# A change to a kernel

A Trainium2 kernel in raw Bass. Each change is traced through the code before it is run; then its result is given, and at the end why.

## The inputs

From the reference program:

~~~python
D_MODEL = 1024
BATCH = 1
SEQ = 2048
DEPTH = 1
DEC_BATCH = 8
DEC_SEQ = 1
PAST_LEN = 16384
PAGE_SIZE = 128
MIX_W = D_MODEL
H_A = D_MODEL // 256
DK = 128
DV = 128
W_A = H_A * DV
QKV_DIM = 2 * H_A * DK + H_A * DV
CONV_W = 4
DN_CHUNK = 64
W_B = MIX_W - W_A
H_B = 4
DH_B = W_B // H_B
GM_CHUNK = 128
D_FF = 4 * D_MODEL
OFF_G = QKV_DIM
OFF_A = OFF_G + W_A
OFF_B = OFF_A + H_A
OFF_U = OFF_B + H_A
OFF_V = OFF_U + W_B
PROJ_DIM = OFF_V + W_B
EPS = 1e-6
kernel_name = "hymba_gdn_gmlp_decode_step"
_drawn_inputs = setup_inputs
def setup_inputs(seed: int = 0) -> dict:
    key = jax.random.key(seed)
    ks = jax.random.split(key, 20)
    f32 = jnp.float32
    def nrm(k, shape, scale):
        return jax.random.normal(k, shape, f32) * scale
    dt = jnp.exp(jax.random.uniform(ks[8], (DEPTH, H_A), f32, math.log(1e-3), math.log(1e-1)))
    return {
        'x_prompt': nrm(ks[0], (BATCH, SEQ, D_MODEL), 1.0),
        'x_sample': nrm(ks[1], (DEC_BATCH, DEC_SEQ, D_MODEL), 1.0),
        'state_delta': nrm(ks[2], (DEPTH, DEC_BATCH, H_A, DK, DV), 0.05),
        'state_conv': nrm(ks[3], (DEPTH, DEC_BATCH, CONV_W - 1, QKV_DIM), 1.0),
        'norm_mix_g': 1.0 + nrm(ks[4], (DEPTH, D_MODEL), 0.05),
        'w_in': nrm(ks[5], (DEPTH, D_MODEL, PROJ_DIM), D_MODEL ** -0.5),
        'conv_w': nrm(ks[6], (DEPTH, CONV_W, QKV_DIM), CONV_W ** -0.5),
        'A_log': jnp.log(jax.random.uniform(ks[7], (DEPTH, H_A), f32, 1.0, 16.0)),
        'dt_bias': dt + jnp.log(-jnp.expm1(-dt)),
        'o_norm_g': 1.0 + nrm(ks[9], (DEPTH, DV), 0.05),
        'v_norm_g': 1.0 + nrm(ks[10], (DEPTH, W_B), 0.05),
        'w_s': nrm(ks[11], (DEPTH, H_B, GM_CHUNK, GM_CHUNK), GM_CHUNK ** -0.5),
        'b_s': 1.0 + nrm(ks[12], (DEPTH, H_B, GM_CHUNK), 0.1),
        'w_o': nrm(ks[13], (DEPTH, MIX_W, D_MODEL), MIX_W ** -0.5),
        'norm_ffn_g': 1.0 + nrm(ks[14], (DEPTH, D_MODEL), 0.05),
        'w_up': nrm(ks[15], (DEPTH, D_MODEL, D_FF), D_MODEL ** -0.5),
        'w_down': nrm(ks[16], (DEPTH, D_FF, D_MODEL), D_FF ** -0.5),
        'norm_f_g': 1.0 + nrm(ks[17], (D_MODEL,), 0.05),
    }
def setup_inputs(seed=0):
    import zlib
    import numpy as np
    out = dict(_drawn_inputs(seed))
    spreads = {}
    factors = {'o_norm_g': 3.177}
    for name, (base, spread) in spreads.items():
        noise = np.random.default_rng([zlib.crc32(name.encode()), seed]).standard_normal(out[name].shape)
        drawn = base * np.exp(spread * noise) if base else spread * noise
        out[name] = __import__('jax').numpy.asarray(drawn.astype(out[name].dtype))
    for name, factor in factors.items():
        out[name] = (out[name] * factor).astype(out[name].dtype)
    return out
~~~

## The kernel

This version passes the check below. Parts that the changes do not touch are left out, as marked.

~~~python
from contextlib import ExitStack
import concourse.bass as bass
from concourse import mybir
F32 = mybir.dt.float32
F32R = mybir.dt.float32r
I32 = mybir.dt.int32
ALU = mybir.AluOpType
ACT = mybir.ActivationFunctionType
AX = mybir.AxisListType
P = 128
D = 1024
KT = D // P
T = 2048
NCH = T // P
NS = 8
TW = T + NS
H = 4
DK = 128
HW = H * DK
QKV = 3 * HW
# ... lines 21 to 23 left out
NCONV = QKV // P
# ... lines 25 to 32 left out
def heads(ap, n=H):
    return ap.rearrange("p (h d) -> p h d", h=n)
# ... lines 35 to 38 left out
def wait(eng, sem, value):
    if isinstance(value, int) and value <= 0:
        return
    eng.wait_ge(sem, value)
class Own:
    def __init__(self, sem):
        self.sem, self.n = sem, 0
# ... lines 46 to 51 left out
def rsqrt(eng, sem, base, r, m, tmp, fused=False):
# ... lines 53 to 70 left out
    rsqrt(dve, sem, base, r, m, tmp, fused=True)
# ... lines 72 to 86 left out
    def scales(self, eng, pair, col, n=2, r=P):
# ... lines 88 to 92 left out
    def scaled(self, eng, pair, col, out, src, gain, r=P):
        eng.wait_ge(self.refined, (pair + 1) * RSQRT_STEPS)
        return eng.scalar_tensor_tensor(out=out, in0=src, scalar=self.rs[0:r, col:col + 1], in1=gain[0:r, :],
                                        op0=ALU.mult, op1=ALU.mult)
class Norm(Stats):
    def __init__(self, c, st, tag, gain, junk, xn, hi, lo, bank, two_banks):
        super().__init__(c, st, tag, junk)
        self.gain, self.xn, self.hi, self.lo, self.bank, self.two_banks = gain, xn, hi, lo, bank, two_banks
        self.xn_made, self.turned, self.hi_made, self.lo_made = (c.sem(tag + n) for n in
# ... lines 102 to 104 left out
    def turn(self, pe, m, k, r=P):
        pe.wait_ge(self.xn_made, m + 1)
        for half in range(2):
# ... lines 108 to 112 left out
            last.then_inc(self.turned, 1)
    def cut_hi(self, act, m, k, cols, r=P):
        for half in range(2):
            act.wait_ge(self.turned, m * 2 + half + 1)
            act.activation(self.hi[:, 4 * half:4 * half + 4, cols], heads(self.bank(k, half)[:, 0:4 * r]),
                           ACT.Copy).then_inc(self.hi_made, 1)
    def cut_lo(self, dve, m, k, cols, r=P):
        for half in range(2):
            dve.wait_ge(self.hi_made, m * 2 + half + 1)
            dve.tensor_tensor(self.lo[:, 4 * half:4 * half + 4, cols], heads(self.bank(k, half)[:, 0:4 * r]),
                              self.hi[:, 4 * half:4 * half + 4, cols].bitcast(F32), ALU.subtract).then_inc(self.lo_made, 1)
# ... lines 124 to 150 left out
def softplus_gates(c, st, ab_tok, rows, cols, a_log, dtb, g, beta, tag):
    sb, sem = st.sb, c.sem
# ... lines 153 to 163 left out
    def dve(eng):
        bc = lambda ap: ap.unsqueeze(1).to_broadcast(shape)
# ... lines 166 to 174 left out
        own_d.did(eng, eng.tensor_tensor(x[:], x[:], bc(nea[:]), ALU.mult))
        eng.tensor_scalar(g, x[:], -1.0, None, ALU.mult).then_inc(g_made, 1)
    return act, dve, g_made
NB5 = 5
# ... lines 179 to 184 stand in the diff
LAST_KEYS = 17
ROWS = [*range(8), None, *range(8, 16)]
NORM_GROUPS = [[0, 1], [2, 3], [4, 5], [6, 7], [8], [9, 10], [11, 12], [13, 14], [15, 16]]
# ... lines 188 to 193 left out
def steps_at():
    total = sum((HALF - 1 - j) * j for j in range(1, HALF - 1))
    tiles = range(LAST_KEYS + 1, NT)
    out, done, j = {t: [] for t in tiles}, 0, 1
    for n, t in enumerate(tiles):
        while j < HALF - 1 and (done < total * (n + 1) / len(tiles) or t == NT - 1):
            out[t].append(j)
            done += (HALF - 1 - j) * j
# ... lines 202 to 204 left out
def gates(c, io, st, bank, const_made):
    nc, sem = c.nc, c.sem
    al = st.sb("al_b", [P, H])
    dtb = st.sb("dtb_b", [P, H])
    ab_turned, sums, sums_copied, loaded = sem("ab_turned"), sem("sums"), sem("sums_copied"), sem("al_loaded")
# ... lines 210 to 221 left out
    def sp(eng, step):
        if step == 1:
            eng.dma_start(al[:], io["A_log"][0:1, :].to_broadcast([P, H])).then_inc(loaded, 16)
            eng.dma_start(dtb[:], io["dt_bias"][0:1, :].to_broadcast([P, H])).then_inc(loaded, 16)
        else:
            eng.wait_ge(gT_made, 1)
            eng.dma_start(io["g_dram"], gT[:]).then_inc(g_stored, 16)
# ... lines 229 to 242 left out
    def act(eng, step):
        if step == 1:
            eng.wait_ge(loaded, 32)
# ... lines 246 to 253 left out
        else:
            eng.wait_ge(g_turned, 1)
            eng.activation(gT[:], bank[0][0:NCH * H, P:2 * P], ACT.Copy).then_inc(gT_made, 1)
    def dve(eng, step):
        if step == 1:
            eng.wait_ge(loaded, 32)
# ... lines 260 to 270 left out
class Keys:
    def __init__(self, c, io, room, bank, ga_exp):
        self.c, self.io, self.bank, self.ga_exp = c, io, bank, ga_exp
        tile = lambda n: room[:, n * HW:(n + 1) * HW]
        self.kt, self.em, self.nm = [tile(0), tile(1)], [tile(2), tile(3)], [tile(4), tile(5)]
        self.blk = room[:, 0:HALF * HALF].rearrange("p (i j) -> p i j", j=HALF)
        self.part = c.ab_room[:, 0:1024]
        names = """kt_loaded0 kt_loaded1 em_loaded0 em_loaded1 n_stored0 n_stored1 kk_ready dif_made sel_made e_made diag_made ss_made ms_made rsqrt alpha_made negb_made n_made
            blk_loaded tb_made tb_stored negg_made""".split()
# ... lines 280 to 282 left out
        self.nv = io["n_dram"].rearrange("(b h c) (i j) -> b c i h j", b=2, h=H, j=HALF)
        self.pv = io["p_dram"].rearrange("(f p) t -> p f t", p=P)
    def load(self, sp, n):
        s = self.s
        wait(sp, s["kk_ready"], n - 1)
        sp.dma_start(heads(self.kt[n % 2]), self.pv[:, H:2 * H, n * P:(n + 1) * P]).then_inc(s[f"kt_loaded{n % 2}"], 16)
        wait(sp, s["n_made"], n - 1)
        sp.dma_start(self.em[n % 2], self.io["g_dram"][n * H:(n + 1) * H, :].rearrange("(a h) i -> a (h i)", a=1)
                     .to_broadcast([P, HW])).then_inc(s[f"em_loaded{n % 2}"], 16)
    def store(self, sp, n):
        sp.wait_ge(self.s["n_made"], n + 1)
        nm, stored = heads(self.nm[n % 2]), self.s[f"n_stored{n % 2}"]
        for b in range(2):
            at = slice(b * HALF, (b + 1) * HALF)
            sp.dma_start(self.nv[b, n], nm[at, :, at]).then_inc(stored, 16)
        sp.dma_start(self.io["n21_dram"][n].rearrange("i (h j) -> i h j", h=H), nm[HALF:P, :, 0:HALF]).then_inc(stored, 16)
    def load_blocks(self, sp):
# ... lines 300 to 309 stand in the diff
        pool.tensor_tensor(heads(em), heads(em), along(self.c.ga[:, n, 2, :]), ALU.subtract).then_inc(s["dif_made"], 1)
        pool.wait_ge(s["dif_made"], n + 1)
        pool.affine_select(out=heads(em), in_=heads(em), compare_op=ALU.is_ge, fill=NEVER, base=-1,
                           pattern=[[0, H], [-1, P]], channel_multiplier=1).then_inc(s["sel_made"], 1)
# ... lines 314 to 316 left out
    def products(self, pe, n):
        pe.wait_ge(self.s[f"kt_loaded{n % 2}"], 16 * (n // 2 + 1))
        wait(pe, self.s["n_made"], n - 1)
        for h in range(H):
            k = head(self.kt[n % 2], h)
# ... lines 322 to 347 left out
        if n == NCH - 1:
            dve.tensor_tensor(c.negg[:], c.negb[:], c.ga[:, :, 3, :], ALU.mult).then_inc(s["negg_made"], 1)
    def eliminate(self, dve, j):
# ... lines 351 to 356 stand in the diff
        part = self.part[:, 0:rows * cols].rearrange("p (i j) -> p i j", j=cols)
# ... lines 358 to 365 stand in the diff
    sb = st.sb
    h_hi = sb("h_hi", [P, KT, TW], F32R)
    h_lo = sb("h_lo", [P, KT, TW], F32R)
    w_raw = sb("w_raw", [P, 2, KT, P])
    w_hi = [sb(f"w_hi{i}", [P, KT, P], F32R) for i in range(2)]
    w_lo = [sb(f"w_lo{i}", [P, KT, P], F32R) for i in range(2)]
    line = sb("line", [P, 3 + T])
    y = sb("y", [P, T])
    room = sb("room", [P, HALF * HALF])[:, :]
# ... lines 375 to 379 left out
    cw_rows = slice(32, 60)
# ... lines 381 to 386 left out
    turned, hi_made, lo_made = sem("n_turned"), sem("n_hi_made"), sem("n_lo_made")
# ... lines 388 to 391 left out
    p_ready = sem("p_ready")
# ... lines 393 to 401 left out
    keys = Keys(c, io, room, (psum[5], psum[6]), ga_exp)
# ... lines 403 to 416 left out
    with nc.Block() as block:
        @block.sync
        def _(eng):
# ... lines 420 to 427 left out
            eng.dma_start(gain, io["norm_mix_g"][0:1, :].to_broadcast([P, D])).then_inc(gain_loaded, 16)
# ... lines 429 to 439 left out
            for t in range(NT):
                eng.wait_ge(wlo_made, t + 1)
                if t + 2 < NT:
# ... lines 443 to 452 left out
                for n in KEYS_AT.get(t + 1, []):
                    if n == 0:
                        eng.wait_ge(y_stored, 16 * H)
                    keys.load(eng, n)
                for n in KEYS_AT.get(t, []):
# ... lines 458 to 464 stand in the diff
            identity(c, eng, const_made)
            for g, group in enumerate(NORM_GROUPS):
                cols, r = slice(group[0], group[-1] + 1), rows_of(group[0])
                eng.wait_ge(squared, group[-1] + 1)
# ... lines 469 to 472 left out
            for n in range(NCH):
                keys.decay(eng, n)
        @block.scalar
        def _(eng):
# ... lines 477 to 484 left out
            def cut_hi(i):
                r = rows_of(i)
                for half in range(2):
                    n = 2 * i + half
                    eng.wait_ge(turned, n + 1)
                    eng.activation(h_hi[:, 4 * half:4 * half + 4, cols_of(i)], heads(n_banks[n % 3][:, 0:4 * r]),
                                   ACT.Copy).then_inc(hi_made, 1)
            def split_hi(t):
# ... lines 493 to 495 left out
                else:
                    wait(eng, p_ready, (t - 2) * NB5)
                m = width(t)
                eng.activation(w_hi[t % 2][:, :, 0:m], w_raw[:, t % 2, :, 0:m], ACT.Copy).then_inc(whi_made, 1)
            def copy_ab(g):
                cols = blocks()[g][1]
                eng.wait_ge(ab_ready, g + 1)
                eng.activation(c.ab[:, cols], psum[7][0:2 * H, 0:cols.stop - cols.start], ACT.Copy).then_inc(ab_free, 1)
# ... lines 504 to 516 left out
            for t in range(1, NT):
# ... lines 518 to 526 left out
                for g, cols, bank in blocks():
                    eng.wait_ge(p_ready, (t - 1) * NB5 + g + 1)
# ... lines 529 to 543 left out
        def _(eng):
            def normalise(i):
                group = next(g for g, members in enumerate(NORM_GROUPS) if i in members)
                r = rows_of(i)
                eng.wait_ge(refined, (group + 1) * RSQRT_STEPS)
                eng.scalar_tensor_tensor(out=xn[0:r, i % 2, :], in0=source(i), scalar=rs[0:r, i:i + 1], in1=gain[0:r, :],
                                         op0=ALU.mult, op1=ALU.mult).then_inc(xn_made, 1)
            def cut_lo(i):
                r = rows_of(i)
                for half in range(2):
                    n = 2 * i + half
                    eng.wait_ge(hi_made, n + 1)
                    eng.tensor_tensor(h_lo[:, 4 * half:4 * half + 4, cols_of(i)], heads(n_banks[n % 3][:, 0:4 * r]),
                                      h_hi[:, 4 * half:4 * half + 4, cols_of(i)].bitcast(F32), ALU.subtract).then_inc(lo_made, 1)
            def split_lo(t):
                eng.wait_ge(whi_made, t + 1)
                m = width(t)
                eng.tensor_tensor(w_lo[t % 2][:, :, 0:m], w_raw[:, t % 2, :, 0:m], w_hi[t % 2][:, :, 0:m].bitcast(F32),
                                  ALU.subtract).then_inc(wlo_made, 1)
# ... lines 563 to 603 left out
        def _(eng):
            def turn(i):
                r = rows_of(i)
                eng.wait_ge(xn_made, i + 1)
                for half in range(2):
# ... lines 609 to 613 left out
                    last.then_inc(turned, 1)
            def product(t, g):
# ... lines 616 to 622 left out
                three_pass(eng, bank, [(w_hi[s][:, k, 0:m], w_lo[s][:, k, 0:m], h_hi[:, k, cols], h_lo[:, k, cols])
                                       for k in range(KT)]).then_inc(p_ready if t else ab_ready, 1)
# ... lines 625 to 638 left out
            for t in range(2, NT):
# ... lines 640 to 645 left out
                if t in (2, 3):
                    g_pe(eng, t)
                for n in KEYS_AT.get(t, []):
                    keys.products(eng, n)
# ... lines 650 to 662 stand in the diff
        eng.wait_ge(masked, 1)
        for h in range(H):
            last = eng.transpose(head(psum[3], h), ws[:, h, :], c.ident[:])
        last.then_inc(turned, 1)
# ... lines 667 to 682 stand in the diff
        return [sb(f"{name}{i}", list(shape), dt) for i in range(2)]
    kt, qt, qe, kd, gg, ut = (two(n) for n in ("kt", "qt", "qe", "kd", "gg", "ut"))
    vraw, graw, braw, av, qkm, vbn = (sb(n, [P, HW]) for n in ("vraw", "graw", "braw", "av", "qkm", "vbn"))
    junk, junk_q, vt, gt, gb, dif, emQ, eg = (sb(n, [P, HW]) for n in ("junk", "junk_q", "vt", "gt", "gb", "dif", "emQ", "eg"))
    U, R, w, oa, ob = (sb(n, [P, HW]) for n in ("U", "R", "w", "oa", "ob"))
    T64, N21 = two("T64", (P, H * HALF)), two("N21", (P, H * HALF))
    xs = sb("xs", [HALF, H * HALF])
    ssq, ss8, oss = sb("mx_ssq", [P, H]), sb("mx_ss8", [P, 1]), sb("mx_oss", [P, H])
# ... lines 691 to 700 stand in the diff
        qkm_made oa_part s_updated
        xs_made oTa_hi oTb_hi eg_made v_copied g_copied q_squared vb_squared kd_made e_made w_made o_squared
        oa_made dif_made sel_made ob_made qe_made gg_made""".split()
    s = {n: sem("m_" + n) for n in names}
    pv = io["p_dram"].rearrange("(f p) t -> p f t", p=P)
    tv = io["t_dram"].rearrange("(b h c) (i j) -> b c i h j", b=2, h=H, j=HALF)
    rows_of = lambda n: slice(n * P, (n + 1) * P)
    def stages(n):
        return [x if 0 <= x < NCH else None for x in (n, n - 1, n - 2)]
    def raw_tile(f, group):
        return pv[:, group * H:(group + 1) * H, rows_of(f)]
# ... lines 712 to 715 left out
    def by_head(pe, bank, lhsT, rhs, opens=True, closes=True, group=False):
        for h in range(H):
            last = pe.matmul(head(bank, h), head(lhsT, h), head(rhs, h), start=(h == 0 if group else True) and opens,
                             stop=(h == H - 1 if group else True) and closes, skip_group_check=group)
        return last
    def pe_out(pe, o, half, part):
        hi, lo, bank, cols = oT_hi[o % 2], oT_lo[o % 2], (bG, bH)[half], slice(half * 512, (half + 1) * 512)
        if (o, half, part) == (0, 0, 0):
            pe.wait_ge(wo_lo_made, KT)
# ... lines 725 to 733 left out
    def pe_pass(pe, n):
# ... lines 735 to 738 left out
        if L:
# ... lines 740 to 743 left out
            by_head(pe, bO, kt[q % 2], S).then_inc(s["p_ready"], 1)
# ... lines 745 to 749 left out
        if F:
            pe.wait_ge(s["v_loaded"], 16 * (f + 1))
            wait(pe, s["q_squared"], f)
            turn(pe, bD, vraw).then_inc(s["pt_v"], 1)
            pe.wait_ge(s["gate_loaded"], 16 * (f + 1))
            wait(pe, s["qkm_made"], f)
            turn(pe, bE, graw).then_inc(s["pt_g"], 1)
# ... lines 757 to 764 left out
        if L:
            pe.wait_ge(s["qe_made"], q + 1)
            by_head(pe, bO, qe[q % 2], S, closes=False, group=True)
            pe.wait_ge(s["w_made"], q + 1)
            pe.wait_ge(s["qkm_made"], q + 1)
            by_head(pe, bO, qkm, w, opens=False, group=True).then_inc(s["o_ready"], 1)
# ... lines 771 to 777 stand in the diff
            pe.wait_ge(s["g_copied"], f + 1)
            turn(pe, bE, kt[f % 2]).then_inc(s["pt_k"], 1)
            pe.wait_ge(s["vb_loaded"], 16 * (f + 1))
# ... lines 781 to 787 stand in the diff
                                 start=True, stop=True)
            last.then_inc(s["x_ready"], 1)
        if O:
            pe_out(pe, o, 1, 1)
        if F:
            pe.wait_ge(s["kd_made"], f + 1)
            by_head(pe, bE, kt[f % 2], qt[f % 2]).then_inc(s["qk_ready"], 1)
            pe.wait_ge(s["xs_made"], f + 1)
            for h in range(H):
                last = pe.matmul(head(bY[0:HALF, :], h, HALF), head(T64[f % 2][0:HALF, :], h, HALF), head(xs[:, :], h, HALF),
                                 start=True, stop=True)
            last.then_inc(s["y_ready"], 1)
    def x1_add(dve, o, half):
        cols = slice(half * 512, (half + 1) * 512)
# ... lines 802 to 804 left out
        dve.tensor_tensor(x1[o % 2][:, cols], (bG, bH)[half], xres[o % 2][:, cols], ALU.add).then_inc(s["x1_made"], 1)
    def build_u(dve, f):
        t = heads(T64[f % 2][:])
        u = heads(U[:])
        q32 = HALF // 2
        for b in range(2):
            for a in range(2):
                at = b * HALF + a * q32
                dve.transpose(u[at:at + q32, :, at:at + q32], t[at:at + q32, :, a * q32:(a + 1) * q32])
            low, up = b * HALF + q32, b * HALF
            ins = dve.transpose(u[up:up + q32, :, low:low + q32], t[low:low + q32, :, 0:q32])
        ins.then_inc(s["u_turned"], 1)
    def dve_pass(dve, n):
# ... lines 818 to 821 left out
        if L:
            dve.wait_ge(s["p_ready"], q + 1)
# ... lines 824 to 828 left out
        if O:
            dve.wait_ge(s["oTa_hi"], o + 1)
            dve.tensor_tensor(oT_lo[o % 2][:, 0:H, :], heads(bX), oT_hi[o % 2][:, 0:H, :].bitcast(F32),
                              ALU.subtract).then_inc(s["oTa_lo"], 1)
        if L:
            dve.wait_ge(s["gm_ready"], q + 1)
# ... lines 835 to 841 stand in the diff
                dve.wait_ge(s["zeroed"], 3)
            build_u(dve, f)
        if O:
            x1_add(dve, o, 0)
        if L:
            dve.wait_ge(s["oTb_hi"], q + 1)
            dve.tensor_tensor(oT_lo[q % 2][:, H:KT, :], heads(ob[:]), oT_hi[q % 2][:, H:KT, :].bitcast(F32),
                              ALU.subtract).then_inc(s["oTb_lo"], 1)
# ... lines 850 to 858 left out
        if F:
            dve.wait_ge(s["vb_squared"], f + 1)
            dve.tensor_scalar(ms[:, H:H + 1], ss8[:], 1.0 / HW, EPS, ALU.mult, ALU.add).then_inc(s["ms_made"], 1)
        if F or L:
            dve.wait_ge(s["ms_made"], n + min(n + 1, NCH))
            dve_rsqrt(dve, s["rsqrt"], n * DVE_RSQRT_STEPS, rs[:], ms[:], rt[:])
        if L:
# ... lines 866 to 871 stand in the diff
            dve.tensor_tensor(heads(av[:]), heads(vt[:]), along(c.alpha[:, f, :]), ALU.mult).then_inc(s["av_made"], 1)
            dve.wait_ge(s["q_squared"], f + 1)
            dve.tensor_scalar(epsq[f % 2][:], ssq[:], EPS, DK * EPS, ALU.add, ALU.mult).then_inc(s["epsq_made"], 1)
        if F:
            dve.wait_ge(s["qk_ready"], f + 1)
# ... lines 877 to 880 left out
            dve.wait_ge(s["y_ready"], f + 1)
            dve.tensor_copy(heads(U[0:HALF, :])[:, :, HALF:P], heads(bY[0:HALF, 0:H * HALF])).then_inc(s["u_final"], 1)
    def act_pass(act, n):
        f, q, o = stages(n)
        F, L, O = f is not None, q is not None, o is not None
        if F:
            act.wait_ge(s["gb_loaded"], 16 * (f + 1))
            wait(act, s["qe_made"], f)
            act.activation(eg[:], gb[:], ACT.Exp).then_inc(s["eg_made"], 1)
            act.wait_ge(s["sel_made"], f + 1)
            act.activation(emQ[:], emQ[:], ACT.Exp).then_inc(s["e_made"], 1)
        if O:
            act.wait_ge(s["oT_ready"], o + 1)
            wait(act, s["wo_ready"], 2 * (o - 1))
            act.activation(oT_hi[o % 2][:, 0:H, :], heads(bX), ACT.Copy).then_inc(s["oTa_hi"], 1)
        if F:
            act.wait_ge(s["pt_v"], f + 1)
            wait(act, s["av_made"], f)
            act.activation(vt[:], bD, ACT.Copy).then_inc(s["v_copied"], 1)
            act.wait_ge(s["pt_g"], f + 1)
            wait(act, s["gg_made"], f)
            act.activation(gt[:], bE, ACT.Copy).then_inc(s["g_copied"], 1)
        if L:
            act.wait_ge(s["w_ready"], q + 1)
            wait(act, s["sd_ready"], q)
            act.activation(w[:], bY, ACT.Copy).then_inc(s["w_made"], 1)
            act.wait_ge(s["ob_made"], q + 1)
            wait(act, s["wo_ready"], 2 * (q - 1))
            act.activation(oT_hi[q % 2][:, H:KT, :], heads(ob[:]), ACT.Copy).then_inc(s["oTb_hi"], 1)
# ... lines 910 to 913 left out
        if F:
            act.wait_ge(s["pt_k"], f + 1)
            for h in range(H):
                ins = act.activation(head(kd[f % 2], h), head(bE, h), ACT.Copy, scale=ga[:, f, 4, h:h + 1])
            ins.then_inc(s["kd_made"], 1)
            act.wait_ge(s["pt_b"], f + 1)
# ... lines 920 to 927 left out
            act.activation(xs[:], bY[0:HALF, 0:H * HALF], ACT.Copy).then_inc(s["xs_made"], 1)
    def pool_pass(pool, n):
# ... lines 930 to 934 left out
        if F:
            pool.wait_ge(s["gb_loaded"], 16 * (f + 1))
            pool.tensor_tensor(heads(dif[:]), heads(gb[:]), along(ga[:, f, 2, :]), ALU.subtract).then_inc(s["dif_made"], 1)
            pool.wait_ge(s["dif_made"], f + 1)
            wait(pool, s["qkm_made"], f)
# ... lines 940 to 946 stand in the diff
        if L:
            pool.wait_ge(s["ob_sum"], q + 1)
            pool.wait_ge(s["ut_loaded"], 16 * (q + 1))
# ... lines 950 to 978 stand in the diff
            sp.wait_ge(s["x1_made"], 2 * (n - 2))
# ... lines 980 to 987 stand in the diff
            wait(sp, s["ob_made"], n - 1)
# ... lines 989 to 1012 stand in the diff
            sp.wait_ge(s["x1_stored1"], 8 * NCH)
# ... lines 1014 to 1031 stand in the diff
        @block.scalar
        def _(act):
            for n in range(PASSES):
                act_pass(act, n)
                if n < 2:
                    for k in range(4 * n, 4 * n + 4):
# ... lines 1038 to 1046 stand in the diff
    sb = st.sb
    N = NS
    names = """states_loaded small_loaded acc_made silu_made raw_turned turned ab_turned tok_made squared ms_made
        rsqrt knT_ready kT_made kv_ready qs_ready egb_made s_decayed delta_made outer_ready outer_added o_summed osq oms_made
        o_made oT_ready oT_hi_made oT_lo_made y_ready stored rows_made rest_made eg_ready eg_made masks_made""".split()
# ... lines 1052 to 1056 left out
    acc, part = sb("s_acc", [P, NCONV, N]), sb("s_part", [P, NCONV, N])
    qkvT, gateT = sb("s_qkvT", [P, NCONV, N]), sb("s_gateT", [P, H, N])
    rows = sb("s_rows", [N, QKV])
    prow = sb("s_prow", [3, QKV])
    tok = [sb(f"s_tok{i}", [N, HW]) for i in range(6)]
    sq = sb("s_sq", [N, 3 * HW])
# ... lines 1063 to 1068 left out
    delta, o, qk_prod, qkd = sb("s_delta", [N, HW]), sb("s_o", [N, HW]), sb("s_qk_prod", [N, HW]), sb("s_qkd", [N, H])
# ... lines 1070 to 1080 left out
    with nc.Block() as block:
        @block.sync
        def _(eng):
            eng.dma_start(al[:], io["A_log"][0:1, :].to_broadcast([N, H])).then_inc(s["small_loaded"], 16)
            eng.dma_start(dtb[:], io["dt_bias"][0:1, :].to_broadcast([N, H])).then_inc(s["small_loaded"], 16)
# ... lines 1086 to 1092 left out
            eng.dma_start(io["new_conv_sample"][0, :, 2, :], rows[:]).then_inc(s["stored"], 16)
# ... lines 1094 to 1100 left out
        def _(pe):
# ... lines 1102 to 1115 left out
            last.then_inc(s["turned"], 1)
# ... lines 1117 to 1121 left out
            pe.wait_ge(s["eg_made"], 1)
# ... lines 1123 to 1148 left out
            for half in range(2):
                cols = slice(half * 512, (half + 1) * 512)
                three_pass(pe, y_banks[half], [(oT_hi[:, k, :], oT_lo[:, k, :], c.wo_hi[:, k, cols], c.wo_lo[:, k, cols])
                                               for k in range(KT)]).then_inc(s["y_ready"], 1)
# ... lines 1153 to 1163 left out
        def _(act):
# ... lines 1165 to 1170 left out
            act.wait_ge(s["turned"], 1)
            for i, bk in enumerate((0, 1, 5)):
                act.activation(sq[:, i * HW:(i + 1) * HW], bank[bk], ACT.Square).then_inc(s["squared"], 1)
            act.wait_ge(g_made, 1)
            own_a.did(act, act.activation(eg[:], g[:, 0, :], ACT.Exp))
            act.activation(egm[:, 0, :], eg[:], ACT.Copy).then_inc(s["rest_made"], 1)
            act.wait_ge(s["o_summed"], 1)
            act.activation(sq[:, 0:HW], o[:], ACT.Square).then_inc(s["osq"], 1)
            act.wait_ge(s["oT_ready"], 1)
            act.activation(oT_hi[:], psum[7][:, 0:KT * N].rearrange("p (k t) -> p k t", k=KT), ACT.Copy).then_inc(s["oT_hi_made"], 1)
        @block.vector
        def _(dve):
# ... lines 1183 to 1190 left out
            dve.tensor_tensor(acc[:], acc[:], part[:], ALU.add).then_inc(s["acc_made"], 1)
            dve.wait_ge(s["raw_turned"], 1)
            for i in range(3):
                dve.tensor_copy(rows[:, i * 512:(i + 1) * 512], bank[i]).then_inc(s["rows_made"], 1)
# ... lines 1195 to 1202 left out
            dve.tensor_scalar(ms[:, 8:9], ss[:, 8:9], 1.0 / HW, EPS, ALU.mult, ALU.add).then_inc(s["ms_made"], 1)
# ... lines 1204 to 1214 left out
            dve.tensor_tensor(egm[:], eg[:].unsqueeze(1).to_broadcast([N, N, H]), along(i8, H), ALU.mult).then_inc(s["eg_made"], 1)
# ... lines 1216 to 1258 left out
            dve.tensor_tensor(oT_lo[:], psum[7][:, 0:KT * N].rearrange("p (k t) -> p k t", k=KT), oT_hi[:].bitcast(F32),
                              ALU.subtract).then_inc(s["oT_lo_made"], 1)
            for u in range(4):
                update(u)
            for half in range(2):
                cols = slice(half * 512, (half + 1) * 512)
                dve.wait_ge(s["y_ready"], half + 1)
# ... lines 1266 to 1268 left out
def ffn(c, io, stack):
    nc, sem, psum = c.nc, c.sem, c.psum
# ... lines 1271 to 1322 left out
    with nc.Block() as block:
        @block.sync
        def _(eng):
# ... lines 1326 to 1339 left out
            eng.dma_start(gain[:], io["norm_ffn_g"][0:1, :].to_broadcast([P, D])).then_inc(s["gain_loaded"], 16)
# ... lines 1341 to 1348 left out
            eng.dma_start(fgain[:], io["norm_f_g"].rearrange("(a d) -> a d", a=1).to_broadcast([P, D])).then_inc(s["fgain_loaded"], 16)
# ... lines 1350 to 1383 left out
        def _(pool):
# ... lines 1385 to 1389 left out
            for pair in range(2):
                finals[0].scales(pool, pair, 2 * pair)
                for m in (2 * pair, 2 * pair + 1):
                    row = slot(0, m)
                    pool.tensor_tensor(row, row, finals[0].rs[:, m:m + 1].to_broadcast([P, D]), ALU.mult).then_inc(row_scaled, 1)
# ... lines 1395 to 1405 left out
        def _(act):
            def up_hi_cut(t, p):
                act.wait_ge(up_loaded[p], (t - p) * 8 + 16)
                wait(act, s["z_ready"], (t - 1) * NZ + 1)
                act.activation(up_hi[p][:], up_raw[:, p], ACT.Copy).then_inc(s["up_hi_made"], 1)
            def group(blk, gi, par, last):
                for j in range(GH):
# ... lines 1413 to 1416 left out
                    act.wait_ge(s["y_ready"], outputs_before(blk, gi) + 1)
                    act.activation(dn_hi[:, j, :], dn_raw[:], ACT.Copy).then_inc(s["dn_hi_made"], 1)
# ... lines 1419 to 1479 left out
        def _(dve):
            def up_lo_cut(t, p):
                dve.wait_ge(s["up_hi_made"], t + 1)
                dve.tensor_tensor(up_lo[p][:], up_raw[:, p], up_hi[p][:].bitcast(F32), ALU.subtract).then_inc(s["up_lo_made"], 1)
            def add(blk, gi, unit):
                u, toks, half, bank, dst = unit
                dve.wait_ge(s["y_ready"], outputs_before(blk, gi) + u + 2)
                dve.tensor_tensor(dst, bank, dst, ALU.add).then_inc(s["y_added"], 1)
            def group(blk, gi, par, last):
                for j in range(GH):
# ... lines 1490 to 1493 left out
                    dve.tensor_tensor(dn_lo[:, j, :], dn_raw[:], dn_hi[:, j, :].bitcast(F32), ALU.subtract).then_inc(s["dn_lo_made"], 1)
                    for b, cols, bank in zblocks(blk, par * GH + j):
# ... lines 1496 to 1502 left out
                        dve.tensor_tensor(z_lo[:, j, cols], sq, z_hi[:, j, cols].bitcast(F32), ALU.subtract).then_inc(s["zlo_made"], 1)
# ... lines 1504 to 1513 left out
            dve.sem_inc(s["zlo_made"], 1)
            dve.sem_inc(s["sqr_made"], 2)
            dve.sem_inc(s["y_added"], 1)
# ... lines 1517 to 1561 left out
        def _(pe):
            def up_block(t, p, zb):
                b, cols, bank = zb
                pe.wait_ge(s["relu_made"], t * NZ + b + 1)
                three_pass(pe, bank, [(up_hi[p][:, k, :], up_lo[p][:, k, :], h_hi[:, k, cols], h_lo[:, k, cols])
                                      for k in range(KT)]).then_inc(s["z_ready"], 1)
# ... lines 1568 to 1577 left out
            def down_group(blk, gi, between=None):
# ... lines 1579 to 1588 left out
                for unit in us[0:ZB]:
                    down(unit, [GH - 1], False, True).then_inc(s["y_ready"], 1)
                for unit in us[ZB:]:
                    pe.wait_ge(s["y_added"], before + unit[0] - ZB + 2)
                    down(unit, range(GH), True, True).then_inc(s["y_ready"], 1)
                    if between and unit[0] % 2:
                        between(unit[0] // 2)
            def group(blk, gi, par):
# ... lines 1597 to 1610 left out
            pe.sem_inc(s["y_ready"], 1)
# ... lines 1612 to 1635 left out
def build(nc, named):
    with ExitStack() as stack:
        c, io = Shared(), named
        c.nc = nc
        zeroing = []
        def done(st):
# ... lines 1642 to 1646 left out
            def sem(name):
                mine.append(st.enter_context(nc.semaphore(name)))
                return mine[-1]
# ... lines 1650 to 1665 left out
        io["g_dram"] = nc.dram_tensor("g_dram", (NCH * H, P), F32).ap()
        io["n_dram"] = nc.dram_tensor("n_dram", (2 * H * NCH, HALF * HALF), F32).ap()
        io["n21_dram"] = nc.dram_tensor("n21_dram", (NCH, HALF, H * HALF), F32).ap()
        io["t_dram"] = nc.dram_tensor("t_dram", (2 * H * NCH, HALF * HALF), F32).ap()
        c.psum = [stack.enter_context(nc.psum_tensor(f"bank{i}", [P, 512], F32)) for i in range(8)]
# ... lines 1671 to 1692 left out
                c.S = k2.sb("S", [P, HW])
                c.wsT = k2.sb("wsT", [P, HW])
                c.b_row = k2.sb("b_row", [P, HW])
                c.o_gain = k2.sb("o_gain", [P, P])
                c.v_gain = k2.sb("v_gain", [P, HW])
                c.wo_hi = k2.sb("wo_hi", [P, KT, D], F32R)
                c.wo_lo = k2.sb("wo_lo", [P, KT, D], F32R)
# ... lines 1700 to 1723 left out
    arrays, io = {}, {}
# ... lines 1725 to 1727 left out
        io[name] = nc.dram_tensor(f"in_{name}_dram", a.shape, _mybir.dt.from_np(a.dtype), kind="ExternalInput").ap()
    for name, shape in _OUTS:
        io[name] = nc.dram_tensor(f"out_{name}_dram", shape, _mybir.dt.float32, kind="ExternalOutput").ap()
# ... lines 1731 to 1733 left out
~~~

## The check

Each version is built for the chip and then run in the instruction-level simulator with its race detector on. The run must end, and the outputs must be finite and agree with the reference within bounds. A version can fail by a data race, a semaphore race, a deadlock, NaN or inf, wrong values, a read of memory that it has not written, or a refusal by the build. The simulator fills memory that was never written with NaN and refuses most reads of bytes that still belong to an earlier tile. The race detector takes semaphore waits and drains, with what follows from them, as order. Queue order serves between TensorE's matmuls and transposes, except in the row-tile case below; on another engine it does not order a compute instruction's write after an earlier compute instruction's read, whatever the distance. It also counts as data races, when nothing orders them, two engines on one PSUM bank and 32-partition quadrant, reads included; two matmuls from different row tiles of one tiling mode into one bank and quadrant; and two Pool instructions in which different Q7 cores both read or both write the same 16 partitions, the cores being counted from each operand's start partition. A wait on an engine's compute instruction covers its earlier compute instructions. Most reads of SBUF or PSUM bytes last written under another tensor's name are refused, padding included.

## Change 1, to the kernel above

~~~diff
--- before.py
+++ after.py
@@ -179,6 +179,7 @@
 WB = 412
 HALF = P // 2
 NEVER = 1000.0
+EARLY_ROWS = 48
 TILES = [None] + [*range(4, 8), *range(0, 4), *range(8, 12), *range(20, 24), *range(12, 16), *range(16, 20)]
 NT = len(TILES)
 KEYS_AT = {**{6 + n: [n] for n in range(7)}, **{13 + n: [7 + 2 * n, 8 + 2 * n] for n in range(4)}, 17: [15]}
@@ -300,10 +301,10 @@
         sp.wait_ge(self.s["n_stored0"], 24 * NCH)
         sp.wait_ge(self.s["n_stored1"], 24 * NCH)
         sp.dma_start(self.blk.rearrange("p i j -> p (i j)"), self.io["n_dram"]).then_inc(self.s["blk_loaded"], 16)
-    def store_blocks(self, sp):
-        sp.wait_ge(self.s["tb_made"], 1)
-        sp.dma_start(self.io["t_dram"], self.blk.rearrange("p i j -> p (i j)")).then_inc(self.s["tb_stored"], 16)
-        sp.wait_ge(self.s["tb_stored"], 16)
+    def store_blocks(self, sp, part):
+        rows = (slice(0, EARLY_ROWS), slice(EARLY_ROWS, HALF))[part]
+        sp.wait_ge(self.s["tb_made"], 1 + part)
+        sp.dma_start(self.io["t_dram"].rearrange("p (i j) -> p i j", j=HALF)[:, rows, :], self.blk[:, rows, :]).then_inc(self.s["tb_stored"], 16)
     def decay(self, pool, n):
         em, s = self.em[n % 2], self.s
         pool.wait_ge(s[f"em_loaded{n % 2}"], 16 * (n // 2 + 1))
@@ -351,6 +352,7 @@
         blk, s = self.blk, self.s
         if j == 1:
             dve.wait_ge(s["blk_loaded"], 16)
+            dve.memset(self.blk.rearrange("p i j -> p (i j)")[:, 0:HALF * HALF:HALF + 1], 1.0)
         rows, cols = HALF - 1 - j, j
         col = blk[:, j + 1:HALF, j:j + 1].to_broadcast([P, rows, cols])
         row = blk[:, j:j + 1, 0:j].to_broadcast([P, rows, cols])
@@ -358,8 +360,8 @@
         below = blk[:, j + 1:HALF, 0:j]
         self.own.did(dve, dve.tensor_tensor(part, col, row, ALU.mult))
         self.own.did(dve, dve.tensor_tensor(below, below, part, ALU.add))
-        if j == HALF - 2:
-            dve.memset(self.blk.rearrange("p i j -> p (i j)")[:, 0:HALF * HALF:HALF + 1], 1.0).then_inc(s["tb_made"], 1)
+        if j in (EARLY_ROWS - 2, HALF - 2):
+            dve.sem_inc(s["tb_made"], 1)
 def project(c, io, stack):
     nc, sem, psum = c.nc, c.sem, c.psum
     st = Stage(nc, stack)
@@ -458,7 +460,10 @@
                     keys.store(eng, n)
                 if t == LAST_KEYS:
                     keys.load_blocks(eng)
-            keys.store_blocks(eng)
+                if t == NT - 2:
+                    keys.store_blocks(eng, 0)
+            keys.store_blocks(eng, 1)
+            eng.wait_ge(keys.s["tb_stored"], 32)
             eng.wait_ge(y_stored, NF * 16)
         @block.gpsimd
         def _(eng):
@@ -650,13 +655,14 @@
 def mix_constants(c, io, ws):
     nc, sem, psum = c.nc, c.sem, c.psum
     loaded, masked, turned, copied = sem("ws_loaded"), sem("ws_masked"), sem("ws_turned"), sem("ws_copied")
+    gains_loaded = sem("gains_loaded")
     def sp(eng):
+        eng.dma_start(c.o_gain[:], io["o_norm_g"][0:1, :].to_broadcast([P, P])).then_inc(gains_loaded, 16)
+        eng.dma_start(c.v_gain[:], io["v_norm_g"][0:1, :].to_broadcast([P, HW])).then_inc(gains_loaded, 16)
         eng.dma_start(ws, io["w_s"][0].rearrange("h i j -> i h j")).then_inc(loaded, 16)
         eng.dma_start(c.b_row[:], io["b_s"].rearrange("a h i -> a (h i)").to_broadcast([P, HW])).then_inc(loaded, 16)
-        eng.dma_start(c.o_gain[:], io["o_norm_g"][0:1, :].to_broadcast([P, P])).then_inc(loaded, 16)
-        eng.dma_start(c.v_gain[:], io["v_norm_g"][0:1, :].to_broadcast([P, HW])).then_inc(loaded, 16)
     def pool(eng):
-        eng.wait_ge(loaded, 64)
+        eng.wait_ge(loaded, 32)
         eng.affine_select(out=ws, in_=ws, compare_op=ALU.is_ge, fill=0.0, base=0,
                           pattern=[[0, H], [-1, P]], channel_multiplier=1).then_inc(masked, 1)
     def pe(eng):
@@ -667,16 +673,16 @@
     def dve(eng):
         eng.wait_ge(turned, 1)
         eng.tensor_copy(c.wsT[:], psum[3][:, :]).then_inc(copied, 1)
-    return sp, pool, pe, dve, copied
+    return sp, pool, pe, dve, copied, gains_loaded
 PASSES = NCH + 2
-PART = 2 * KT * 3 // 4
+WO_ROOMS = 4
 def mix(c, io, stack):
     nc, sem, psum = c.nc, c.sem, c.psum
     st = Stage(nc, stack)
     sb = st.sb
     sqo = sb("sqo", [P, HW])
-    w_sp, w_pool, w_pe, w_dve, ws_copied = mix_constants(c, io, heads(sqo[:]))
-    wo_loaded = [sem("wo_loaded0"), sem("wo_loaded1")]
+    w_sp, w_pool, w_pe, w_dve, ws_copied, gains_loaded = mix_constants(c, io, heads(sqo[:]))
+    wo_loaded = [sem(f"wo_loaded{i}") for i in range(WO_ROOMS)]
     wo_hi_made, wo_lo_made = sem("wo_hi_made"), sem("wo_lo_made")
     bX, bY, bO, bD, bE, bF, bG, bH = (b[:, :] for b in psum)
     def two(name, shape=(P, HW), dt=F32):
@@ -691,10 +697,10 @@
     ms, rt, rs = (sb("mx_" + n, [P, H + 1]) for n in ("ms", "rt", "rs"))
     epsq = two("mx_epsq", (P, H))
     xres, x1 = two("xres", (P, D)), two("x1", (P, D))
-    wo_raw = (x1[1][:], xres[1][:])
+    wo_raw = (x1[0][:], xres[0][:], x1[1][:], xres[1][:])
     oT_hi, oT_lo = two("oT_hi", (P, KT, P), F32R), two("oT_lo", (P, KT, P), F32R)
     S, ga = c.S, c.ga
-    names = """kt_loaded qt_loaded v_loaded gate_loaded vb_loaded ut_loaded gb_loaded t64_loaded n21_loaded xres_loaded0 xres_loaded1
+    names = """kt_loaded qt_loaded0 qt_loaded1 v_loaded gate_loaded vb_loaded ut_loaded gb_loaded t64_loaded0 t64_loaded1 n21_loaded0 n21_loaded1 xres_loaded0 xres_loaded1
         x1_stored0 x1_stored1 delta_stored         zeroed
         pt_v pt_g pt_b pt_q pt_k qk_ready x_ready y_ready p_ready gm_ready w_ready o_ready sd_ready oT_ready wo_ready
         x1_made oTa_lo oTb_lo ob_sum u_turned u_final r_made ms_made rsqrt epsq_made vbn_made av_made
@@ -771,7 +777,7 @@
             pe.wait_ge(s["kd_made"], q + 1)
             by_head(pe, bX, kd[q % 2], w).then_inc(s["sd_ready"], 1)
         if F:
-            pe.wait_ge(s["qt_loaded"], 16 * (f + 1))
+            pe.wait_ge(s[f"qt_loaded{f % 2}"], 16 * (f // 2 + 1))
             pe.wait_ge(s["v_copied"], f + 1)
             turn(pe, bD, qt[f % 2]).then_inc(s["pt_q"], 1)
             pe.wait_ge(s["kt_loaded"], 16 * (f + 1))
@@ -781,7 +787,7 @@
             if L:
                 pe.wait_ge(s["ob_sum"], q + 1)
             turn(pe, bF, braw).then_inc(s["pt_b"], 1)
-            pe.wait_ge(s["n21_loaded"], 16 * (f + 1))
+            pe.wait_ge(s[f"n21_loaded{f % 2}"], 16 * (f // 2 + 1))
             pe.wait_ge(s["u_turned"], f + 1)
             for h in range(H):
                 last = pe.matmul(head(bY[0:HALF, :], h, HALF), head(N21[f % 2][HALF:P, :], h, HALF), head(U, h)[HALF:P, HALF:P],
@@ -835,7 +841,7 @@
             wait(dve, s["oTb_lo"], q)
             dve.tensor_tensor(ob[:], bF, c.b_row[:], ALU.add).then_inc(s["ob_sum"], 1)
         if F:
-            dve.wait_ge(s["t64_loaded"], 32 * (f + 1))
+            dve.wait_ge(s[f"t64_loaded{f % 2}"], 32 * (f // 2 + 1))
             if L:
                 dve.wait_ge(s["w_ready"], q + 1)
             if f == 0:
@@ -866,6 +872,8 @@
             wait(dve, s["oT_ready"], q)
             dve.tensor_tensor(heads(oa[:]), heads(bO), along(rs[:, 0:H]), ALU.mult).then_inc(s["oa_part"], 1)
         if F:
+            if f == 0:
+                dve.wait_ge(gains_loaded, 32)
             dve.scalar_tensor_tensor(out=vbn[:], in0=bF, scalar=rs[:, H:H + 1], in1=c.v_gain[:],
                                      op0=ALU.mult, op1=ALU.mult).then_inc(s["vbn_made"], 1)
             dve.wait_ge(s["v_copied"], f + 1)
@@ -940,7 +948,7 @@
             pool.affine_select(out=heads(emQ[:]), in_=heads(dif[:]), compare_op=ALU.is_ge, fill=-NEVER, base=0,
                                pattern=[[0, H], [1, P]], channel_multiplier=-1).then_inc(s["sel_made"], 1)
             pool.wait_ge(s["eg_made"], f + 1)
-            pool.wait_ge(s["qt_loaded"], 16 * (f + 1))
+            pool.wait_ge(s[f"qt_loaded{f % 2}"], 16 * (f // 2 + 1))
             if f >= 2:
                 pool.wait_ge(s["o_ready"], f - 1)
             pool.tensor_tensor(qe[f % 2][:], qt[f % 2][:], eg[:], ALU.mult).then_inc(s["qe_made"], 1)
@@ -950,29 +958,42 @@
             pool.tensor_tensor(ob[:], ob[:], ut[q % 2][:], ALU.mult).then_inc(s["ob_made"], 1)
         if F:
             pool.wait_ge(s["g_copied"], f + 1)
+            if f == 0:
+                pool.wait_ge(gains_loaded, 32)
             pool.tensor_tensor(heads(gg[f % 2][:]), heads(gt[:]), across(c.o_gain[:]), ALU.mult).then_inc(s["gg_made"], 1)
     def load_raw(sp, f):
-        wait(sp, s["u_turned"], f - 1)
-        wait(sp, s["y_ready"], f - 1)
-        for b in range(2):
-            sp.dma_start(heads(T64[f % 2][b * HALF:(b + 1) * HALF, :]), tv[b, f]).then_inc(s["t64_loaded"], 16)
-        sp.dma_start(N21[f % 2][HALF:P, :], io["n21_dram"][f]).then_inc(s["n21_loaded"], 16)
-        wait(sp, s["qk_ready"], f - 1)
-        wait(sp, s["qe_made"], f - 1)
-        sp.dma_start(heads(qt[f % 2][:]), raw_tile(f, 0)).then_inc(s["qt_loaded"], 16)
-        wait(sp, s["dif_made"], f)
-        wait(sp, s["eg_made"], f)
-        sp.dma_start(gb[:], io["g_dram"][f * H:(f + 1) * H, :].rearrange("(a h) i -> a (h i)", a=1)
-                     .to_broadcast([P, HW])).then_inc(s["gb_loaded"], 16)
-        wait(sp, s["p_ready"], f - 1)
-        sp.dma_start(heads(kt[f % 2][:]), raw_tile(f, 1)).then_inc(s["kt_loaded"], 16)
-        for tile, group, loaded, turned in ((vraw, 2, "v_loaded", "pt_v"), (graw, 3, "gate_loaded", "pt_g"),
-                                            (braw, 5, "vb_loaded", "pt_b")):
-            wait(sp, s[turned], f)
+        def turned_tile(tile, group, loaded, done):
+            wait(sp, s[done], f)
             sp.dma_start(heads(tile[:]), raw_tile(f, group)).then_inc(s[loaded], 16)
+        def inverse():
+            wait(sp, s["u_turned"], f - 1)
+            wait(sp, s["y_ready"], f - 1)
+            for b in range(2):
+                sp.dma_start(heads(T64[f % 2][b * HALF:(b + 1) * HALF, :]), tv[b, f]).then_inc(s[f"t64_loaded{f % 2}"], 16)
+            sp.dma_start(N21[f % 2][HALF:P, :], io["n21_dram"][f]).then_inc(s[f"n21_loaded{f % 2}"], 16)
+        def queries():
+            wait(sp, s["qk_ready"], f - 1)
+            wait(sp, s["qe_made"], f - 1)
+            sp.dma_start(heads(qt[f % 2][:]), raw_tile(f, 0)).then_inc(s[f"qt_loaded{f % 2}"], 16)
+        def decay():
+            wait(sp, s["dif_made"], f)
+            wait(sp, s["eg_made"], f)
+            sp.dma_start(gb[:], io["g_dram"][f * H:(f + 1) * H, :].rearrange("(a h) i -> a (h i)", a=1)
+                         .to_broadcast([P, HW])).then_inc(s["gb_loaded"], 16)
+        def keys_tile():
+            wait(sp, s["p_ready"], f - 1)
+            sp.dma_start(heads(kt[f % 2][:]), raw_tile(f, 1)).then_inc(s["kt_loaded"], 16)
+        def values():
+            turned_tile(vraw, 2, "v_loaded", "pt_v")
+            turned_tile(graw, 3, "gate_loaded", "pt_g")
+        def gmlp_rows():
+            turned_tile(braw, 5, "vb_loaded", "pt_b")
+        for part in ((values, queries, keys_tile, gmlp_rows, decay, inverse) if f == 0 else
+                     (inverse, queries, decay, keys_tile, values, gmlp_rows)):
+            part()
     def load_w_o(sp, k):
-        wait(sp, wo_lo_made, k - 1)
-        sp.dma_start(wo_raw[k % 2], io["w_o"][0, k * P:(k + 1) * P, :]).then_inc(wo_loaded[k % 2], 16)
+        wait(sp, wo_lo_made, k - WO_ROOMS + 1)
+        sp.dma_start(wo_raw[k % WO_ROOMS], io["w_o"][0, k * P:(k + 1) * P, :]).then_inc(wo_loaded[k % WO_ROOMS], 16)
     def sp_pass(sp, n):
         f, q, o = stages(n)
         if n >= 3:
@@ -980,8 +1001,8 @@
             sp.dma_start(io["x1_dram"][rows_of(n - 3), :], x1[(n - 3) % 2][:]).then_inc(s[f"x1_stored{(n - 3) % 2}"], 16)
         if 1 <= n <= NCH:
             r = n - 1
-            if r == 1:
-                sp.wait_ge(wo_lo_made, KT)
+            if r < 2:
+                sp.wait_ge(wo_lo_made, KT - 3 + 2 * r)
             wait(sp, s["x1_made"], 2 * (r - 1))
             sp.dma_start(xres[r % 2][:], io["x_prompt"][0, rows_of(r), :]).then_inc(s[f"xres_loaded{r % 2}"], 16)
         if n < NCH:
@@ -989,24 +1010,24 @@
             sp.dma_start(heads(ut[n % 2][:]), raw_tile(n, 4)).then_inc(s["ut_loaded"], 16)
         if n + 1 < NCH:
             load_raw(sp, n + 1)
-        if n < 2:
-            for k in (range(2, 6) if n == 0 else range(6, KT)):
-                load_w_o(sp, k)
     def cut_w_o_hi(act, k):
-        act.wait_ge(wo_loaded[k % 2], 16 * (k // 2) + 16)
-        act.activation(c.wo_hi[:, k, :], wo_raw[k % 2], ACT.Copy).then_inc(wo_hi_made, 1)
+        act.wait_ge(wo_loaded[k % WO_ROOMS], 16 * (k // WO_ROOMS) + 16)
+        act.activation(c.wo_hi[:, k, :], wo_raw[k % WO_ROOMS], ACT.Copy).then_inc(wo_hi_made, 1)
     def cut_w_o_lo(dve, k):
         dve.wait_ge(wo_hi_made, k + 1)
-        dve.tensor_tensor(c.wo_lo[:, k, :], wo_raw[k % 2], c.wo_hi[:, k, :].bitcast(F32), ALU.subtract).then_inc(wo_lo_made, 1)
+        dve.tensor_tensor(c.wo_lo[:, k, :], wo_raw[k % WO_ROOMS], c.wo_hi[:, k, :].bitcast(F32), ALU.subtract).then_inc(wo_lo_made, 1)
     with nc.Block() as block:
         @block.sync
         def _(sp):
             load_raw(sp, 0)
             w_sp(sp)
-            load_w_o(sp, 0)
-            load_w_o(sp, 1)
+            for k in range(WO_ROOMS):
+                load_w_o(sp, k)
             for n in range(PASSES + 1):
                 sp_pass(sp, n)
+                if n == 0:
+                    for k in range(WO_ROOMS, KT):
+                        load_w_o(sp, k)
             sp.wait_ge(s["s_updated"], NCH)
             sp.dma_start(io["new_delta_prompt"][0, 0].rearrange("h k v -> k h v"), heads(S[:])).then_inc(s["delta_stored"], 16)
             sp.wait_ge(s["x1_stored0"], 8 * NCH)
@@ -1014,18 +1035,20 @@
             sp.wait_ge(s["delta_stored"], 16)
         @block.tensor
         def _(pe):
-            w_pe(pe)
-            pe.wait_ge(ws_copied, 1)
             for n in range(PASSES):
                 pe_pass(pe, n)
+                if n == 0:
+                    w_pe(pe)
+                    pe.wait_ge(ws_copied, 1)
         @block.vector
         def _(dve):
             dve.memset(S[:], 0.0).then_inc(s["zeroed"], 1)
             dve.memset(U[:], 0.0).then_inc(s["zeroed"], 1)
             dve.memset(ms[:], 1.0).then_inc(s["zeroed"], 1)
-            w_dve(dve)
             for n in range(PASSES + 1):
                 dve_pass(dve, n)
+                if n == 0:
+                    w_dve(dve)
                 if n < 2:
                     for k in range(4 * n, 4 * n + 4):
                         cut_w_o_lo(dve, k)
@@ -1038,9 +1061,10 @@
                         cut_w_o_hi(act, k)
         @block.gpsimd
         def _(pool):
-            w_pool(pool)
             for n in range(PASSES):
                 pool_pass(pool, n)
+                if n == 0:
+                    w_pool(pool)
 def sample(c, io, stack):
     nc, sem, psum = c.nc, c.sem, c.psum
     st = Stage(nc, stack)
~~~

### Trace

1. The hunks in order:
- `EARLY_ROWS = 48` is added.
- `store_blocks` is split into two parts over `blk` and `t_dram`, gated by `tb_made` and counted by `tb_stored`.
- `eliminate`: the diagonal memset moves to j = 1, and `tb_made` rises by `sem_inc` at j = 46 and j = 62.
- `project` SP: part 0 is stored at t = NT - 2, part 1 after the loop, then a wait for 32.
- `mix_constants`: the gains get `gains_loaded`, and Pool waits for 32 on `loaded`.
- `mix`: `WO_ROOMS = 4`, with `wo_raw` over `x1[0]`, `xres[0]`, `x1[1]`, `xres[1]`.
- `qt_loaded`, `t64_loaded` and `n21_loaded` are split by parity.
- The DVE and Pool wait for `gains_loaded` at f = 0.
- `load_raw` is cut into parts and reordered for f = 0.
- `load_w_o`, `cut_w_o_hi` and the guard before the `xres` load get new counts; in `cut_w_o_lo` only the index of `wo_raw` changes.
- `w_pe`, `w_dve` and `w_pool` move behind pass 0.

2. Are rows 0 to 47 final when part 0 is stored? Step j writes `below = blk[:, j + 1:HALF, 0:j]`. Row 47 is last written by j = 46, and j = 47 starts at row 48. Part 0 reads rows 0:48. Later steps only read row 47 beside the DMA. Part 1 covers 48:64, so all of `t_dram` is written. Closed.

3. Does `sem_inc` fire too early? The Trainium skill's PSUM page warns that an increment on a sequencer instruction is no completion signal. Here `self.own.did(...)` stands before it. The body of `did` is left out, but `own_a.did(act, act.activation(eg[:], ...))` is followed directly by a read of `eg`, which fits a wait inside `did`. With that wait the last add is complete before `sem_inc`.

4. Does the early memset clash? It writes flat positions 65i. The first product at j = 1 reads 64i + 1 for i from 2 and position 64, none of them a multiple of 65 in range. It writes `part`, which is other memory. The wait on that product also covers the memset. Steps never touch the diagonal. Closed.

5. Can SP block at t = NT - 2 = 23? The total work is 63·1953 - 81375 = 41664, or 5952 per tile over seven tiles. At t = 22 the bound is 29760 and the last j is 41 (sum 30422). At t = 23 the bound is 35712; j = 46 reaches 34592, and 47 and 48 follow. So j = 46 runs in the DVE's tile 23. SP issued the weights of tile 24 at t = 22. The y stores stand in lines left out, ahead of the new wait in the same trip; nothing printed makes tile 23 need SP's trip 24.

6. The constants: `loaded` gets two DMAs, 32 in all, and Pool waits for 32. `gains_loaded` gets 32; the DVE waits before its first `c.v_gain` read and Pool before its first `c.o_gain` read. `c.b_row` is read at n = 1 by the DVE after `w_dve` waited for `turned`, which follows Pool's wait on `loaded`. Closed.

7. `w_pe` now writes `psum[3]`, which is bD, after pass 0. Could ACT still be reading q in bD? PE has waited for `xs_made` ≥ 1, and that increment is on the last ACT instruction of `act_pass(0)`. The instructions that square q are in left-out lines of the same pass, and the release name is `q_squared`. A wait on `xs_made` covers earlier ACT instructions. The DVE copies bD after `turned`, and PE waits for `ws_copied` before pass 1. `ws` lies in `sqo`; those transposes finish before pass 1's output product. Closed as far as printed.

8. Parity semaphores: f = 0 and f = 1 each bring `t64_loaded` of their parity to 32, f = 2 to 64. The wait `32 * (f // 2 + 1)` gives 32, 32, 64. `n21` and `qt` give 16, 16, 32. The waits before the loads keep the old f - 1 counts. For f = 0 every wait is at zero, so the reorder is free. Closed.

9. `load_w_o`, by hand. `cut_w_o_lo(k)` raises `wo_lo_made` to k + 1. Loads 0 to 3 need no wait and fill the four rooms. k = 4 waits for 1 (k = 0 done), k = 5 for 2, k = 6 for 3, k = 7 for 4. Each equals (k - 4) + 1, so reuse between weight pieces is guarded. `wo_loaded[k % 4]` reaches 16 and then 32, and the waits are `16 * (k // 4) + 16`. Closed.

10. Does that deadlock? SP waits for up to 4 after `sp_pass(0)`. `load_raw(1)` in that pass needs only first counts of pass 0 (`dif_made`, `eg_made`, `pt_v`, `pt_g`, `pt_b` at 1), whose inputs came from `load_raw(0)`. After pass 0, ACT and the DVE cut k = 0 to 3, giving 4. No cycle.

11. The rooms are then handed to the residual loads. `wo_raw[1]` is `xres[0]`, used by k = 1 and k = 5. `wo_raw[3]` is `xres[1]`, used by k = 3 and k = 7. At n = 1, r = 0:
`if r < 2: sp.wait_ge(wo_lo_made, KT - 3 + 2 * r)`
is a wait for 5. The value 5 means k = 0 to 4 are cut. The last reader of `xres[0]` is `cut_w_o_lo(5)`, whose increment makes 6. At r = 1 the wait is for 7, while `cut_w_o_lo(7)` makes 8.

12. Does anything else order `sp.dma_start(xres[r % 2][:], io["x_prompt"]...)` after k = 5? At r = 0 `wait(sp, s["x1_made"], -2)` returns at once. Before it SP has only `load_w_o(7)`, which waits for 4. The fifth increment comes from `cut_w_o_lo(4)`, which waited for `wo_hi_made` ≥ 5, that is `cut_w_o_hi(4)`. It says nothing of `cut_w_o_hi(5)` on ACT, of `cut_w_o_lo(5)` after it, or even of the arrival of `load_w_o(5)`'s DMA. The DMA page states that two DMAs are ordered only by a completion semaphore, so the two writes to `xres[0]` are unordered as well. `cut_w_o_lo(5)` stands next on the DVE, still reading `wo_raw[1]` when SP is released.

13. As a check on the count, the old guard was `if r == 1: sp.wait_ge(wo_lo_made, KT)` for k = 7 in `xres[1]`, which agrees with k + 1 = 8. The new counts are one short for both rooms. At r = 1, `wait(sp, s["x1_made"], 0)` gives nothing either, so k = 7 in `xres[1]` is exposed in the same way.

14. `x1[0]` and `x1[1]`: the DVE writes `x1` only after PE's output product. `pe_out` waits for `wo_lo_made` ≥ KT at its first part, so both rooms are free. Closed.

15. Weighing: the `xres[0]` load at n = 1 is unordered with both cuts of k = 5 and with that piece's own load, and no printed wait supplies the order on any schedule. `xres[1]` repeats it one pass later. Corrupted weights could follow, but the detector should meet the missing order first. The forecast is a data race on `xres[0]`.

Verdict before the run: it fails with a data race (chance of passing: 3 in 100).

### Result

The version failed with a data race.

~~~text
RaceCondition: Single-core race (core 0)
WRITE(xres0) without proper synchronization with prior op READ(xres0) which is DVE instruction #648, but this WRITE is only synchronized with DVE instructions through #647. The current op is SDMA packets on HWDGE queue of SP (qSPDynamicHW) engines 0,1,2,3,4,5,6,7,8,9,10,11,12,13,14,15 (#186 on engine 0).
Prior Instruction I-8672 : DVE TensorTensor wait:S[wo_hi_made]>=6 out=[dt.float32r@wo_lo_set+5120:[[8192, 128], [1, 1024]]] in=[dt.float32@xres0_set:[[1024, 128], [1, 1024]], dt.float32@wo_hi_set+5120:[[8192, 128], [1, 1024]]] op=AluOpType.subtract  update:S[wo_lo_made]++1
Current Instruction I-5962 :  SP DMACopy wait:S[wo_lo_made]>=5 out=[dt.float32@xres0_set:[[1024, 128], [1, 1024]]] in=[dt.float32@in_x_prompt_dram_set:[[1024, 128], [1, 1024]]] queue=qSPDynamicHW mode=Copy oob_is_err=True cce_op=AluOpType.bypass single_packet=False ant_dge_precooked=True  update:S[m_xres_loaded0]+=16
~~~

## Trying a fix

Steps 11 to 13 found this: the SP write to `xres0` waits for `wo_lo_made` >= 5, while DVE instruction #648, the subtract behind `wo_hi_made` >= 6, makes the sixth count; #647 is one short. The guard must supply 6 and, for `xres1`, 8.

~~~diff
--- before.py
+++ after.py
@@ -1003,5 +1003,5 @@
             r = n - 1
             if r < 2:
-                sp.wait_ge(wo_lo_made, KT - 3 + 2 * r)
+                sp.wait_ge(wo_lo_made, KT - 2 + 2 * r)
             wait(sp, s["x1_made"], 2 * (r - 1))
             sp.dma_start(xres[r % 2][:], io["x_prompt"][0, rows_of(r), :]).then_inc(s[f"xres_loaded{r % 2}"], 16)
~~~

The guard becomes 6 at r = 0 and 8 at r = 1, so the last DVE cut from each room, and through it the ACT cut and the weight load, precede the residual load. Loads 4 to 7 are issued before SP reaches n = 1, and pass 1 uses tiles already requested, so no cycle appears. The remaining risk is a fault hidden behind the first, in the moved constants or the left-out lines; the printed waits make that unlikely. Chance of passing: 88 in 100.

The patched version passed the check.

The run confirms that the guard with 6 and 8 passes; the patched version was not run on a chip. It cures the fault, since each count is exactly the one that the last reader of the room leaves. It gives up none of the change: SP waits one more cut at n = 1 and at n = 2. The same line serves both rooms, and no printed line shows another place to mend.

## Why change 1 failed

The deciding rule is that a wait for a count covers the instructions whose increments it counted and what is ordered before them, but no later instruction; it comes from the code and the message. Before the change `wo_raw` lay over `x1[1]` and `xres[1]` alone, so `xres[0]` needed no guard and the wait for `KT` at r = 1 covered the other room. On a chip the residual load may overwrite w_o rows before they are split. Damage on a chip was not run.

The trace in hindsight. Steps 11 and 12 decided it and hold: the first compares the counts, the second closes the other routes.

Step 3 rested on the left-out body of `did`, step 5 on left-out y stores and step 7 on left-out ACT and PE lines. Step 14 also rested on left-out lines, those of `x1_add`, where the DVE's wait before it writes `x1` is not printed. The pass of the patched version settles those doubts for the simulator only. The `xres[1]` fault of step 13 was not reported in the failing run; it follows from the same arithmetic, and the patched version does not have it, since its guard there is 8.

To carry over. When staging pieces borrow more buffers, recompute for each buffer the count that its last reader leaves, here piece index plus one, and see that the waits before the buffer's next owner writes reach that count or order the last reader in some other way.
